# A change to a kernel

A Trainium2 kernel in Tile for eight cores. Each change is traced through the code before it is run; then its result is given, and at the end why.

## The inputs

From the reference program:

~~~python
D_MODEL = 1024
BATCH = 1
SEQ = 512
DEPTH = 1
CHUNK = 64
MIX_WIDTH = D_MODEL
HEAD_DIM = 64
ATTN_WIDTH = MIX_WIDTH // 2
RWKV_WIDTH = MIX_WIDTH - ATTN_WIDTH
ATTN_Q_HEADS = ATTN_WIDTH // HEAD_DIM
ATTN_KV_HEADS = 2
ATTN_GROUP = ATTN_Q_HEADS // ATTN_KV_HEADS
WINDOW = 128
WINDOW_CHUNKS = WINDOW // CHUNK
ROPE_THETA = 10000.0
RWKV_HEADS = RWKV_WIDTH // HEAD_DIM
RWKV_N = HEAD_DIM
D_DECAY_LORA = 32
D_AAA_LORA = 32
D_GATE_LORA = 96
D_FF = 2816
NORM_EPS = 1e-5
RWKV_GN_EPS = 64e-5
MASK_VALUE = -1e30
Q_COLS = ATTN_Q_HEADS * HEAD_DIM
KV_COLS = ATTN_KV_HEADS * HEAD_DIM
ATTN_COLS = Q_COLS + 2 * KV_COLS
RWKV_R_END = RWKV_WIDTH
RWKV_K_END = 2 * RWKV_WIDTH
RWKV_V_END = 3 * RWKV_WIDTH
RWKV_W_END = RWKV_V_END + D_DECAY_LORA
RWKV_A_END = RWKV_W_END + D_AAA_LORA
RWKV_COLS = RWKV_A_END + D_GATE_LORA
IN_COLS = ATTN_COLS + RWKV_COLS
kernel_name = "hymba_swa_sink_rwkv7_macaron"
~~~

The reference program's inputs, by name, type and shape, before any split over the cores:

~~~text
x: bfloat16 [1, 512, 1024]
ffn1_norm: bfloat16 [1024]
ffn1_w_gate: bfloat16 [1024, 2816]
ffn1_w_up: bfloat16 [1024, 2816]
ffn1_w_down: bfloat16 [2816, 1024]
mix_norm: bfloat16 [1024]
w_in: bfloat16 [1024, 2464]
attn_sinks: bfloat16 [8]
rwkv_shift_mu: bfloat16 [1696]
rwkv_w0: bfloat16 [512]
rwkv_w2: bfloat16 [32, 512]
rwkv_a0: bfloat16 [512]
rwkv_a2: bfloat16 [32, 512]
rwkv_g2: bfloat16 [96, 512]
rwkv_k_k: bfloat16 [512]
rwkv_k_a: bfloat16 [512]
rwkv_r_k: bfloat16 [8, 64]
rwkv_ln_w: bfloat16 [512]
rwkv_ln_b: bfloat16 [512]
w_out: bfloat16 [1024, 1024]
ffn2_norm: bfloat16 [1024]
ffn2_w_gate: bfloat16 [1024, 2816]
ffn2_w_up: bfloat16 [1024, 2816]
ffn2_w_down: bfloat16 [2816, 1024]
final_norm: bfloat16 [1024]
~~~

## The kernel

This version passes the check below.

~~~python
import math
from contextlib import ExitStack
import ml_dtypes
import numpy as np
import concourse.bass as bass
from concourse import mybir
BF = mybir.dt.bfloat16
F32 = mybir.dt.float32
I32 = mybir.dt.int32
ALU = mybir.AluOpType
ACTF = mybir.ActivationFunctionType
AX = ("core_a", "core_b", "hbm")
GROUPS = [list(range(8))]
D = 1024
FF = 352
MT = ((0, 128), (128, 128), (256, 96))
CDEC = 0.5 * math.exp(-0.5)
MAGIC = 1597463007.0 - 2.0**22 - 2.0**30
def input_shard_spec():
    return {
        "ffn1_w_gate": (None, AX),
        "ffn1_w_up": (None, AX),
        "ffn1_w_down": (AX, None),
        "ffn2_w_gate": (None, AX),
        "ffn2_w_up": (None, AX),
        "ffn2_w_down": (AX, None),
        "attn_sinks": (AX,),
        "rwkv_w0": (AX,),
        "rwkv_w2": (None, AX),
        "rwkv_a0": (AX,),
        "rwkv_a2": (None, AX),
        "rwkv_g2": (None, AX),
        "rwkv_k_k": (AX,),
        "rwkv_k_a": (AX,),
        "rwkv_r_k": (AX, None),
        "rwkv_ln_w": (AX,),
        "rwkv_ln_b": (AX,),
    }
def _consts():
    p = np.arange(128)
    ident = np.eye(128, dtype=np.float32)
    sel = (p[:, None] % 16 == np.arange(16)[None, :]).astype(np.float32)
    same = (p[:, None] // 64) == (p[None, :] // 64)
    strict = ((p[:, None] < p[None, :]) & same).astype(np.float32)
    incl = ((p[:, None] <= p[None, :]) & same).astype(np.float32)
    ones = np.ones((128, 128), np.float32)
    blk2 = (p[:, None] // 64 == np.arange(2)[None, :]).astype(np.float32)
    id64 = (p[:, None] % 64 == np.arange(64)[None, :]).astype(np.float32)
    cb = np.concatenate([sel, 0.25 * sel, strict, incl, ones, blk2, id64], axis=1)
    pos = np.arange(512, dtype=np.float32)
    inv = (np.float32(10000.0) ** (-np.arange(0, 64, 2, dtype=np.float32) / np.float32(64))).astype(np.float32)
    ang = (pos[:, None] * inv[None, :]).astype(np.float32)
    cos, sin = np.cos(ang), np.sin(ang)
    cos2 = np.concatenate([cos, cos], 1).T
    sin2 = np.concatenate([-sin, sin], 1).T
    cs = np.stack([cos2, sin2], 1).reshape(64, 2, 2, 2, 128).transpose(2, 3, 0, 1, 4)
    cs = cs.transpose(1, 2, 0, 3, 4).reshape(128, 512)
    smask = np.ones((128, 130), np.float32)
    smask[:, 0] = 0.0
    smask[:, 65] = 0.0
    cf = np.concatenate([cs, smask], axis=1).astype(np.float32)
    return ident.astype(ml_dtypes.bfloat16), cb.astype(ml_dtypes.bfloat16), cf
def kernel(tc, ins, outs):
    nc = tc.nc
    V, S, T, P, SY = nc.vector, nc.scalar, nc.tensor, nc.gpsimd, nc.sync
    id_np, cb_np, cf_np = _consts()
    id_d = nc.inline_tensor(id_np, name="cst_i")
    cb_d = nc.inline_tensor(cb_np, name="cst_b")
    cf_d = nc.inline_tensor(cf_np, name="cst_f")
    with tc.sbuf_pool(name="w", bufs=1) as wp, tc.sbuf_pool(name="act", bufs=2) as ap, tc.psum_pool(
        name="ps", bufs=1
    ) as pp:
        def wt(shape, dt, name, tag=None):
            return wp.tile(shape, dt, name=name, tag=tag or name)
        def st(shape, dt, name, bufs=2):
            return ap.tile(shape, dt, name=name, tag=name, bufs=bufs)
        def pmm(shape=(128, 512), dt=F32):
            return pp.tile(list(shape), dt, name="pmm", tag="mm", bufs=3)
        def psm(shape, dt=F32):
            return pp.tile(list(shape), dt, name="psm", tag="s", bufs=4)
        def pz(shape, dt=F32):
            return pp.tile(list(shape), dt, name="pz", tag="z", bufs=1)
        cb = wt([128, cb_np.shape[1]], BF, "cb")
        cf = wt([128, cf_np.shape[1]], F32, "cf")
        xt = wt([128, 4, D], BF, "xt")
        wg1, wu1 = wt([128, 8, FF], BF, "wg1"), wt([128, 8, FF], BF, "wu1")
        wd1 = wt([128, 3, D], BF, "wd1")
        xo = wt([64, D], BF, "xo")
        prm = wt([48, 128], BF, "prm")
        pr1 = wt([8, 128], BF, "pr1")
        ident = wt([128, 128], BF, "ident")
        wrkv = wt([128, 8, 3, 64], BF, "wrkv")
        wlo = wt([128, 8, 160], BF, "wlo")
        wqkv = wt([128, 8, 384], BF, "wqkv")
        lor = wt([128, 2, 128], BF, "lor")
        g2 = wt([96, 64], BF, "g2")
        lnw, lnb = wt([128, 64], BF, "lnw"), wt([128, 64], BF, "lnb")
        snk = wt([128, 1], BF, "snk")
        wout = wt([128, D], BF, "wout")
        pid = SY.partition_id()
        kvo = (pid // 4) * 64
        x3 = ins["x"][0]
        S.dma_start(out=ident[:], in_=id_d[:])
        SY.dma_start(out=xt[:, 0], in_=x3[0:128])
        S.dma_start(out=pr1[:], in_=ins["ffn1_norm"].rearrange("(a b) -> a b", b=128))
        S.dma_start(out=xt[:, 1], in_=x3[128:256])
        wg_s = ins["ffn1_w_gate"].rearrange("(o p) f -> p o f", p=128)
        wu_s = ins["ffn1_w_up"].rearrange("(o p) f -> p o f", p=128)
        for k in (0, 4):
            SY.dma_start(out=wg1[:, k : k + 4], in_=wg_s[:, k : k + 4])
            SY.dma_start(out=wu1[:, k : k + 4], in_=wu_s[:, k : k + 4])
        def load_down(dst, src):
            SY.dma_start(out=dst[:, 0:2], in_=src[0:256].rearrange("(o p) f -> p o f", p=128))
            SY.dma_start(out=dst[0:96, 2], in_=src[256:352])
        SY.dma_start(out=xt[:, 2], in_=x3[256:384])
        SY.dma_start(out=xt[:, 3], in_=x3[384:512])
        load_down(wd1, ins["ffn1_w_down"])
        SY.dma_start(out=cb[:], in_=cb_d[:])
        xv = x3.rearrange("(i t) d -> i t d", i=4)
        SY.dma_start(out=xo[:], in_=xv[:, bass.ds(pid * 16, 16)])
        w_in = ins["w_in"].rearrange("(o p) f -> p o f", p=128)
        w_r = w_in[:, :, 768:2304].rearrange("p o (j c) -> p o j c", j=3)
        SY.dma_start(out=wlo[:], in_=w_in[:, :, 2304:2464])
        for j in range(3):
            SY.dma_start(out=wrkv[:, :, j], in_=w_r[:, :, j, bass.ds(pid * 64, 64)])
        SY.dma_start(out=wqkv[:, :, 0:64], in_=w_in[:, :, bass.ds(pid * 64, 64)])
        SY.dma_start(out=wqkv[:, :, 128:192], in_=w_in[:, :, bass.ds(kvo + 512, 64)])
        SY.dma_start(out=wqkv[:, :, 256:320], in_=w_in[:, :, bass.ds(kvo + 640, 64)])
        SY.dma_start(out=cf[:], in_=cf_d[:])
        V.memset(prm[:], 0.0)
        for n, nm in enumerate(("mix_norm", "ffn2_norm", "final_norm")):
            P.dma_start(out=prm[8 * n : 8 * n + 8], in_=ins[nm].rearrange("(a b) -> a b", b=128))
        mu = ins["rwkv_shift_mu"]
        mu3 = mu[0:1536].rearrange("(a c) -> a c", a=3)
        SY.dma_start(out=prm[32:35, 0:64], in_=mu3[:, bass.ds(pid * 64, 64)])
        P.dma_start(out=prm[35:36, 0:64], in_=mu[1536:1600].unsqueeze(0))
        for n, nm in enumerate(("rwkv_w0", "rwkv_a0", "rwkv_k_k", "rwkv_k_a")):
            P.dma_start(out=prm[36 + n : 37 + n, 0:64], in_=ins[nm][:].unsqueeze(0))
        P.dma_start(out=prm[40:41, 0:64], in_=ins["rwkv_r_k"][:])
        P.dma_start(out=prm[41:42, 0:96], in_=mu[1600:1696].unsqueeze(0))
        V.memset(lor[:], 0.0)
        SY.dma_start(out=lor[0:32, 0, 0:64], in_=ins["rwkv_w2"][:])
        SY.dma_start(out=lor[32:64, 1, 0:64], in_=ins["rwkv_a2"][:])
        SY.dma_start(out=g2[:], in_=ins["rwkv_g2"][:])
        SY.dma_start(out=snk[:], in_=ins["attn_sinks"][:].partition_broadcast(128))
        SY.dma_start(out=lnw[:], in_=ins["rwkv_ln_w"][:].partition_broadcast(128))
        SY.dma_start(out=lnb[:], in_=ins["rwkv_ln_b"][:].partition_broadcast(128))
        SY.dma_start(out=wout[0:64], in_=ins["w_out"][bass.ds(pid * 64, 64)])
        SY.dma_start(out=wout[64:128], in_=ins["w_out"][bass.ds(pid * 64 + 512, 64)])
        sel1, sel4 = cb[:, 0:16], cb[:, 16:32]
        mask2 = cb[:, 32:288]
        ones = cb[:, 288:416]
        blk2 = cb[:, 416:418]
        id64 = cb[:, 418:482]
        cs = cf[:, 0:512].rearrange("p (h s t) -> p h s t", h=2, s=2)
        smask = cf[:, 512:642]
        warm = wt([128, 512], BF, "warm")
        V.memset(warm[:], 0.0)
        onesf = wt([128, 128], F32, "onesf")
        P.memset(onesf[:], 1.0)
        rc1 = wt([128, 4, D], BF, "rc1")
        rco = wt([128, 4, D], BF, "rco")
        rc2 = wt([128, 4, D], BF, "rc2")
        ha = [wt([128, 8, 8, 2, 16], BF, "ha%d" % h) for h in range(2)]
        hb = [wt([128, 8, 8, 2, 16], BF, "hb%d" % h) for h in range(2)]
        yo = [wt([128, 2, D], BF, "yo%d" % h) for h in range(2)]
        def rsqrt(x, n, scale, eps, name):
            v, y, a = st([128, n], F32, name + "v"), st([128, n], F32, name + "y"), st([128, n], F32, name + "a")
            V.tensor_scalar(
                out=v[:], in0=x, scalar1=-0.5 * scale, scalar2=-0.5 * eps, op0=ALU.mult, op1=ALU.add
            )
            V.tensor_scalar(
                out=y[:].bitcast(I32), in0=v[:].bitcast(I32), scalar1=-0.5, scalar2=MAGIC, op0=ALU.mult, op1=ALU.add
            )
            for _ in range(2):
                V.tensor_tensor(out=a[:], in0=y[:], in1=y[:], op=ALU.mult)
                V.tensor_tensor(out=a[:], in0=a[:], in1=v[:], op=ALU.mult)
                V.scalar_tensor_tensor(out=y[:], in0=a[:], scalar=1.5, in1=y[:], op0=ALU.add, op1=ALU.mult)
            return y
        with tc.collective(
            replica_groups=GROUPS,
            shared_outs=[rc1[:], rco[:], rc2[:], ha[0][:], ha[1][:], hb[0][:], hb[1][:], yo[0][:], yo[1][:]],
            sems=18,
        ) as cc:
            sems = list(cc.sems)
            def exchange(out, src, **kw):
                s = sems.pop(0)
                inc = cc.remote_dma_broadcast_einops(out, src, remote_sem=s, **kw)
                cc.wait_inc(s, inc, acquire=[out])
            pp1 = psm([128, 8], BF)
            T.transpose(pp1[:], pr1[:], ident[0:8, 0:8])
            g1 = wt([128, 8], F32, "g1")
            V.tensor_copy(g1[:], pp1[:])
            h0 = wt([128, 8, 512], BF, "h0")
            ssx = wt([128, 4], F32, "ssx")
            rx = [None, None]
            rb = [None, None]
            def x_load(i):
                pt = psm([128, 8, 128], BF)
                for k in range(8):
                    T.transpose(pt[:, k], xt[:, i, 128 * k : 128 * k + 128], ident[:])
                tk = slice(128 * i, 128 * i + 128)
                V.tensor_tensor(
                    out=h0[:, 0:5, tk],
                    in0=pt[:, 0:5],
                    in1=g1[:, 0:5].unsqueeze(2).broadcast_to([128, 5, 128]),
                    op=ALU.mult,
                )
                for k in range(5, 8):
                    S.activation(out=h0[:, k, tk], in_=pt[:, k], func=ACTF.Copy, scale=g1[:, k : k + 1])
            def x_sq(i):
                junk = st([128, D], BF, "junk", bufs=1)
                S.activation(out=junk[:], in_=xt[:, i], func=ACTF.Square, accum_out=ssx[:, i : i + 1])
            def x_norm(h):
                rx[h] = rsqrt(ssx[:, 2 * h : 2 * h + 2], 2, 1.0 / D, 1e-5, "nx")
                dg = st([128, 2, 128], F32, "dg", bufs=1)
                for i in range(2):
                    V.tensor_scalar(
                        out=dg[:, i], in0=ident[:], scalar1=rx[h][:, i : i + 1], scalar2=None, op0=ALU.mult
                    )
                prb = psm([128, 256])
                T.matmul(prb[:], lhsT=onesf[:], rhs=dg[:].rearrange("p i t -> p (i t)"), start=True, stop=True)
                rb[h] = st([128, 256], F32, "rb")
                S.copy(rb[h][:], prb[:])
            def params():
                V.tensor_copy(prm[32:41, 64:128], prm[32:41, 0:64])
                V.tensor_copy(lor[64:96, 0, 64:128], lor[0:32, 0, 0:64])
                V.tensor_copy(lor[96:128, 1, 64:128], lor[32:64, 1, 0:64])
                pps = psm([128, 48], BF)
                T.transpose(pps[:], prm[:], ident[0:48, 0:48])
                V.tensor_copy(par[:], pps[:])
                V.tensor_scalar(out=par2[:, 0:2], in0=par[:, 36:38], scalar1=0.5, scalar2=None, op0=ALU.mult)
                V.tensor_scalar(out=par2[:, 2:3], in0=par[:, 39:40], scalar1=0.5, scalar2=None, op0=ALU.mult)
                V.tensor_scalar(
                    out=par2[:, 3:4], in0=par[:, 39:40], scalar1=-1.0, scalar2=1.0, op0=ALU.mult, op1=ALU.add
                )
                V.tensor_scalar(out=par2[:, 4:5], in0=par[:, 38:39], scalar1=-0.5, scalar2=None, op0=ALU.mult)
                V.tensor_scalar(
                    out=par2[:, 5:10], in0=par[:, 32:37], scalar1=-1.0, scalar2=1.0, op0=ALU.mult, op1=ALU.add
                )
                V.tensor_scalar(
                    out=par2[:, 10:11], in0=par[:, 41:42], scalar1=-1.0, scalar2=1.0, op0=ALU.mult, op1=ALU.add
                )
                V.tensor_scalar(out=nsn[:], in0=snk[:], scalar1=-1.0, scalar2=None, op0=ALU.mult)
                V.tensor_copy(snf[:], snk[:])
                V.tensor_scalar(out=g2h[:], in0=g2[:], scalar1=0.5, scalar2=None, op0=ALU.mult)
            par, par2 = wt([128, 48], F32, "par"), wt([128, 11], F32, "par2")
            snf, nsn = wt([128, 1], F32, "snf"), wt([128, 1], F32, "nsn")
            g2h = wt([96, 64], BF, "g2h")
            gm, gf, gl = (par[:, 8 * n : 8 * n + 8] for n in range(3))
            mus = [par[:, 32 + n : 33 + n] for n in range(4)]
            mugd = par[0:96, 41:42]
            kk_p, rk_p = par[:, 38:39], par[:, 40:41]
            w0h, a0h, kah, kac, kkn = (par2[:, n : n + 1] for n in range(5))
            nus = [par2[:, 5 + n : 6 + n] for n in range(4)]
            nugd = par2[0:96, 10:11]
            xT = [wt([128, 2, 8, 32], F32, "xT%d" % n) for n in range(4)]
            def x_own():
                pxo = psm([128, 8, 64], BF)
                for k in range(8):
                    T.transpose(pxo[:, k], xo[:, 128 * k : 128 * k + 128], ident[0:64, 0:64])
                S.copy(
                    xT[0][:].rearrange("p h k c -> p k h c"),
                    pxo[:].rearrange("p k (h c) -> p k h c", h=2),
                )
            def partial(i, lhs, rhs, rc, scale=None):
                part = st([128, D], BF, "part", bufs=3)
                for n in range(2):
                    ps = pmm()
                    for j, (l, r) in enumerate(zip(lhs, rhs)):
                        T.matmul(ps[:], lhsT=l, rhs=r[:, 512 * n : 512 * n + 512], start=j == 0, stop=j == len(lhs) - 1)
                    yield 0.65
                    dst = part[:, 512 * n : 512 * n + 512]
                    if n == 0 or i % 2 == 0:
                        S.activation(out=dst, in_=ps[:], func=ACTF.Copy, scale=1.0 if scale is None else scale)
                    elif scale is None:
                        V.tensor_copy(dst, ps[:])
                    else:
                        V.tensor_scalar(out=dst, in0=ps[:], scalar1=scale, scalar2=None, op0=ALU.mult)
                exchange(rc[:, i], part[:], rearrange="R (S q) f -> S (R q) f")
            def ffn(h, rhs, wg, wu, wd, rc, norm=None):
                H = st([128, 3, 256], BF, "H")
                pss, heads = [], {}
                split = (0, 4, 8) if norm is not None and h == 0 else (0, 8)
                def gate_up(m, k0, k1):
                    o, n = MT[m]
                    for gu, w in enumerate((wg, wu)):
                        for k in range(k0, k1):
                            first = k == 0 and gu == 0
                            with ExitStack() as es:
                                if not first:
                                    es.enter_context(tc.issue_after(heads[m].ins))
                                mm = T.matmul(
                                    pss[m][:n, gu],
                                    lhsT=w[:, k, o : o + n],
                                    rhs=rhs(k),
                                    start=first,
                                    stop=k == 7,
                                    skip_group_check=True,
                                )
                            if first:
                                heads[m] = mm
                def glu(m):
                    o, n = MT[m]
                    ps = pss[m]
                    th, t = st([128, 256], F32, "th"), st([128, 256], F32, "tg")
                    gt = ps[:n, 0]
                    if norm is not None:
                        gn = st([128, 256], F32, "gn")
                        V.tensor_tensor(out=gn[:n], in0=ps[:n, 0], in1=norm[0][h][:n], op=ALU.mult)
                        gt = gn[:n]
                    S.activation(out=th[:n], in_=gt, func=ACTF.Tanh, scale=0.5)
                    V.scalar_tensor_tensor(out=t[:n], in0=th[:n], scalar=1.0, in1=gt, op0=ALU.add, op1=ALU.mult)
                    V.tensor_tensor(out=H[:n, m], in0=t[:n], in1=ps[:n, 1], op=ALU.mult)
                if len(split) == 3:
                    pss.extend(pmm([128, 2, 256]) for _ in range(3))
                    for a, b in zip(split[:-1], split[1:]):
                        if b == 8:
                            x_load(2)
                            x_load(3)
                        for m in range(3):
                            gate_up(m, a, b)
                            yield 0.86
                            if m == 2 and b == 4:
                                x_norm(0)
                            if b == 8:
                                glu(m)
                    yield "gu"
                    yield 1.7
                else:
                    for m in range(3):
                        pss.append(pmm([128, 2, 256]))
                        gate_up(m, 0, 4)
                        yield 0.86
                        gate_up(m, 4, 8)
                        yield 0.86
                        glu(m)
                for i in range(2):
                    yield from partial(
                        2 * h + i,
                        [H[:n, m, 128 * i : 128 * i + 128] for m, (o, n) in enumerate(MT)],
                        [wd[:n, m] for m, (o, n) in enumerate(MT)],
                        rc,
                        None if norm is None else norm[1][h][:, i : i + 1],
                    )
            def reduce_norm(h, rc, sel, n, gain, hdst, out_dt_name):
                ps = psm([128, 8, 2, 16])
                for i in range(2):
                    for k in range(8):
                        T.matmul(
                            ps[:, k, i], lhsT=rc[:, 2 * h + i, 128 * k : 128 * k + 128], rhs=sel, start=True, stop=True
                        )
                xn = xT[n + 1][:, h]
                V.tensor_tensor(out=xn, in0=ps[:].rearrange("p k i q -> p k (i q)"), in1=xT[n][:, h], op=ALU.add)
                sq = st([128, 8, 32], BF, "sq")
                S.activation(out=sq[:], in_=xn, func=ACTF.Square)
                xg = st([128, 8, 32], F32, "xg")
                V.tensor_tensor(out=xg[:], in0=xn, in1=gain.unsqueeze(2).broadcast_to([128, 8, 32]), op=ALU.mult)
                yield 1.2
                p2 = psm([128, 32])
                for k in range(8):
                    T.matmul(p2[:], lhsT=ones, rhs=sq[:, k], start=k == 0, stop=k == 7)
                r = rsqrt(p2[:], 32, 1.0 / D, 1e-5, "nr")
                hs = st([128, 8, 2, 16], BF, "hs")
                V.tensor_tensor(
                    out=hs[:].rearrange("p k i q -> p k (i q)"),
                    in0=xg[:],
                    in1=r[:].unsqueeze(1).broadcast_to([128, 8, 32]),
                    op=ALU.mult,
                )
                if hdst is not None:
                    exchange(hdst[:], hs[:], repeat="R p k i q -> S p R k i q")
                yield 1.6
                return hs
            St = [None]
            prev_a = [None]
            prev_g = [None]
            qk = wt([64, 2, 512], BF, "qk")
            vi = wt([128, 4, 64], BF, "vi")
            vm = wt([128, 5, 64], BF, "vm")
            zin = [wt([128, 2, 2, 64], BF, "zin%d" % h) for h in range(2)]
            bt = [wt([128, 2, 2, 64], BF, "bt%d" % h) for h in range(2)]
            kt = [wt([128, 2, 2, 64], BF, "kt%d" % h) for h in range(2)]
            lws = [wt([128, 2, 65], F32, "lws%d" % h) for h in range(2)]
            mixed = [wt([128, 2, 128], BF, "mixed%d" % h) for h in range(2)]
            def mix_init():
                for h in range(2):
                    P.memset(zin[h][:], 0.0)
                    P.memset(bt[h][:], 0.0)
                    P.memset(kt[h][:], 0.0)
                    P.memset(lws[h][:], 0.0)
                P.memset(vm[64:128, 0], 0.0)
                for a, b in ((64, 32), (96, 0), (192, 160), (224, 128)):
                    V.tensor_copy(wqkv[:, :, a : a + 32], wqkv[:, :, b : b + 32])
            def proj(h, dst, w):
                for k in range(8):
                    for i in range(2):
                        T.matmul(dst[64 * i : 64 * i + 64], lhsT=w[:, k], rhs=ha[h][:, :, k, i, :], start=k == 0, stop=k == 7)
            def mix(h):
                pr = pmm([128, 4, 128])
                mu_a = st([128, 4, 129], F32, "mu_a")
                xsh = {}
                def shift(j, nm, dt):
                    proj(h, pr[:, j], wrkv[:, :, j] if j < 3 else wlo[:, :, 0:64])
                    yield 0.5
                    S.activation(out=mu_a[:, j, 1:129], in_=pr[:, j], func=ACTF.Copy, scale=mus[j])
                    if h == 0:
                        V.memset(mu_a[0:64, j, 0:1], 0.0)
                    else:
                        V.tensor_copy(mu_a[0:64, j, 0:1], prev_a[0][64:128, j, 128:129])
                    V.tensor_copy(mu_a[64:128, j, 0:1], mu_a[0:64, j, 128:129])
                    o = st([128, 128], dt, nm)
                    V.scalar_tensor_tensor(
                        out=o[:], in0=pr[:, j], scalar=nus[j], in1=mu_a[:, j, 0:128], op0=ALU.mult, op1=ALU.add
                    )
                    return o
                wa = yield from shift(3, "wa_", BF)
                k_ = yield from shift(1, "k_", F32)
                tw = st([128, 128], BF, "tw")
                S.activation(out=tw[:], in_=wa[:], func=ACTF.Tanh)
                r_ = yield from shift(0, "r_", F32)
                v_ = yield from shift(2, "v_", BF)
                prev_a[0] = mu_a
                z = psm([128, 2, 128])
                T.matmul(z[:, 0], lhsT=lor[:, 0], rhs=tw[:], start=True, stop=True)
                T.matmul(z[:, 1], lhsT=lor[:, 1], rhs=wa[:], start=True, stop=True)
                yield 0.3
                thw, tha = st([128, 128], F32, "thw"), st([128, 128], F32, "tha")
                S.activation(out=thw[:], in_=z[:, 0], func=ACTF.Tanh, scale=0.5, bias=w0h)
                S.activation(out=tha[:], in_=z[:, 1], func=ACTF.Tanh, scale=0.5, bias=a0h)
                V.tensor_scalar(
                    out=lws[h][:, :, 1:65],
                    in0=thw[:].rearrange("p (c t) -> p c t", c=2),
                    scalar1=1.0,
                    scalar2=None,
                    op0=ALU.add,
                )
                cu = st([128, 2, 65], F32, "cu")
                V.tensor_tensor_scan(
                    out=cu[:].rearrange("p c t -> p (c t)"),
                    data0=smask,
                    data1=lws[h][:].rearrange("p c t -> p (c t)"),
                    initial=0.0,
                    op0=ALU.mult,
                    op1=ALU.add,
                )
                e_ = st([128, 2, 65], F32, "e_")
                S.activation(out=e_[:], in_=cu[:], func=ACTF.Exp, scale=-CDEC)
                ei = st([128, 128], F32, "ei")
                S.activation(
                    out=ei[:].rearrange("p (c t) -> p c t", c=2), in_=cu[:, :, 1:65], func=ACTF.Exp, scale=CDEC
                )
                pc = e_[:, :, 64:65]
                pg = pmm([128, 256])
                for k in range(8):
                    T.matmul(
                        pg[0:96],
                        lhsT=wlo[:, k, 64:160],
                        rhs=ha[h][:, :, k].rearrange("p R i q -> p i R q"),
                        start=k == 0,
                        stop=k == 7,
                    )
                mu_g = st([96, 257], F32, "mu_g")
                S.activation(out=mu_g[:, 1:257], in_=pg[0:96], func=ACTF.Copy, scale=mugd)
                if h == 0:
                    V.memset(mu_g[:, 0:1], 0.0)
                else:
                    V.tensor_copy(mu_g[:, 0:1], prev_g[0][:, 256:257])
                prev_g[0] = mu_g
                gd = st([96, 256], F32, "gd")
                V.scalar_tensor_tensor(
                    out=gd[:], in0=pg[0:96], scalar=nugd, in1=mu_g[:, 0:256], op0=ALU.mult, op1=ALU.add
                )
                sg = st([96, 256], BF, "sg")
                S.activation(out=sg[:], in_=gd[:], func=ACTF.Tanh, scale=0.5)
                yield 1.2
                def ch(t):
                    return t.rearrange("p (c t) -> p c t", c=2)
                ar = st([128, 2, 128], BF, "ar")
                bk = st([128, 2, 128], BF, "bk")
                bkd = st([128, 2, 128], BF, "bkd")
                sqk = st([128, 128], BF, "sqk")
                kc = st([128, 128], F32, "kc")
                S.activation(out=sqk[:], in_=k_[:], func=ACTF.Square, scale=kk_p)
                S.activation(out=kc[:], in_=k_[:], func=ACTF.Copy, scale=kac)
                q1, k2 = st([128, 128], F32, "q1"), st([128, 128], F32, "k2")
                V.scalar_tensor_tensor(out=q1[:], in0=tha[:], scalar=1.0, in1=k_[:], op0=ALU.add, op1=ALU.mult)
                V.scalar_tensor_tensor(out=k2[:], in0=q1[:], scalar=kah, in1=kc[:], op0=ALU.mult, op1=ALU.add)
                V.scalar_tensor_tensor(
                    out=ch(ar[:, 0]), in0=ch(k_[:]), scalar=kk_p, in1=e_[:, :, 0:64], op0=ALU.mult, op1=ALU.mult
                )
                V.tensor_tensor(out=ch(ar[:, 1]), in0=ch(r_[:]), in1=e_[:, :, 1:65], op=ALU.mult)
                V.scalar_tensor_tensor(out=bk[:, 0], in0=q1[:], scalar=kkn, in1=ei[:], op0=ALU.mult, op1=ALU.mult)
                V.tensor_tensor(out=bk[:, 1], in0=k2[:], in1=ei[:], op=ALU.mult)
                rk = st([128, 128], BF, "rk")
                V.scalar_tensor_tensor(out=rk[:], in0=r_[:], scalar=rk_p, in1=k2[:], op0=ALU.mult, op1=ALU.mult)
                V.tensor_tensor(
                    out=bkd[:].rearrange("p j (c t) -> p j c t", c=2),
                    in0=bk[:].rearrange("p j (c t) -> p j c t", c=2),
                    in1=pc.unsqueeze(1).broadcast_to([128, 2, 2, 64]),
                    op=ALU.mult,
                )
                yield 2.5
                pss = psm([128, 4])
                T.matmul(pss[:, 0:2], lhsT=sqk[:], rhs=blk2, start=True, stop=True)
                T.matmul(pss[:, 2:4], lhsT=rk[:], rhs=blk2, start=True, stop=True)
                inv, bon = st([128, 2], F32, "inv"), st([128, 2], F32, "bon")
                V.tensor_scalar(out=inv[:], in0=pss[:, 0:2], scalar1=1e-24, scalar2=None, op0=ALU.max)
                V.reciprocal(inv[:], inv[:])
                V.tensor_copy(bon[:], pss[:, 2:4])
                yield 0.2
                gbs = []
                gk = st([128, 2, 2, 128], BF, "gk")
                for i in range(2):
                    b = slice(64 * i, 64 * i + 64)
                    pgm = psm([128, 256])
                    T.matmul(pgm[:], lhsT=bk[b, 0], rhs=ar[b].rearrange("p a t -> p (a t)"), start=True, stop=True)
                    gb_ = st([128, 2, 128], BF, "gb%d" % i)
                    V.scalar_tensor_tensor(
                        out=gb_[:].rearrange("p a t -> p (a t)"),
                        in0=pgm[:],
                        scalar=inv[:, i : i + 1],
                        in1=mask2,
                        op0=ALU.mult,
                        op1=ALU.mult,
                    )
                    gbs.append(gb_)
                yield 0.6
                for i in range(2):
                    pgk = psm([128, 256])
                    b = slice(64 * i, 64 * i + 64)
                    T.matmul(pgk[:], lhsT=bk[b, 1], rhs=ar[b].rearrange("p a t -> p (a t)"), start=True, stop=True)
                    V.tensor_tensor(
                        out=gk[:, i].rearrange("p a t -> p (a t)"), in0=pgk[:], in1=mask2, op=ALU.mult
                    )
                yield 0.6
                ptk = psm([128, 4, 128], BF)
                for j, src in enumerate((ar[:, 0], v_[:], bkd[:, 0], bkd[:, 1])):
                    T.transpose(ptk[:, j], src, ident[:])
                vt = st([128, 2, 64], BF, "vt")
                S.copy(zin[h][:, :, 0], ptk[:, 0].rearrange("p (i c) -> p i c", i=2))
                S.copy(vt[:], ptk[:, 1].rearrange("p (i c) -> p i c", i=2))
                for c in range(2):
                    cs_ = slice(64 * c, 64 * c + 64)
                    V.tensor_tensor(
                        out=bt[h][cs_, :, c],
                        in0=ptk[cs_, 2].rearrange("p (i c) -> p i c", i=2),
                        in1=inv[cs_].unsqueeze(2).broadcast_to([64, 2, 64]),
                        op=ALU.mult,
                    )
                    S.copy(kt[h][cs_, :, c], ptk[cs_, 3].rearrange("p (i c) -> p i c", i=2))
                yield 0.6
                plt = psm([128, 2, 128], BF)
                for i in range(2):
                    T.transpose(plt[:, i], gbs[i][:, 0], ident[:])
                lt = st([128, 2, 128], BF, "lt")
                S.copy(lt[:], plt[:])
                lp = [(lt[:, i], gbs[i][:, 0]) for i in range(2)]
                zp = pz([128, 2, 128])
                T.matmul(
                    zp[:].rearrange("p i c -> p (i c)"),
                    lhsT=ident[:],
                    rhs=zin[h][:].rearrange("p i a c -> p (i a c)"),
                    start=True,
                    stop=False,
                    skip_group_check=True,
                )
                for i in range(2):
                    T.matmul(
                        zp[:, i, 64:128], lhsT=gk[:, i, 0], rhs=vt[:, i], start=False, stop=False, skip_group_check=True
                    )
                for lv in range(6):
                    nlp = []
                    if lv < 5:
                        for i in range(2):
                            pl = psm([128, 2, 128])
                            T.matmul(pl[:, 1], lhsT=lp[i][0], rhs=lp[i][1], start=True, stop=True)
                            if lv < 4:
                                T.matmul(pl[:, 0], lhsT=lp[i][1], rhs=lp[i][0], start=True, stop=True)
                            nl = st([128, 2, 128], BF, "lp%d" % i)
                            lo = 0 if lv < 4 else 1
                            S.copy(nl[:, lo:2], pl[:, lo:2])
                            nlp.append((nl[:, 0], nl[:, 1]))
                    zb = st([128, 2, 128], BF, "zb")
                    V.tensor_copy(zb[:], zp[:])
                    for i in range(2):
                        T.matmul(
                            zp[:, i], lhsT=lp[i][1], rhs=zb[:, i], start=False, stop=lv == 5, skip_group_check=True
                        )
                    lp = nlp
                    yield 0.9
                zf = st([128, 2, 2, 64], BF, "zf")
                V.tensor_copy(zf[:].rearrange("p i a c -> p i (a c)"), zp[:])
                yield 0.6
                pm1 = psm([128, 2, 64])
                for c in range(2):
                    for i in range(2):
                        T.matmul(
                            pm1[64 * i : 64 * i + 64, c], lhsT=zf[:, i, 0], rhs=bt[h][:, i, c], start=True, stop=True
                        )
                m1 = st([128, 2, 64], BF, "m1")
                for c in range(2):
                    V.scalar_tensor_tensor(
                        out=m1[:, c], in0=id64, scalar=pc[:, c], in1=pm1[:, c], op0=ALU.mult, op1=ALU.add
                    )
                pq = psm([128, 128])
                for i in range(2):
                    ib = slice(64 * i, 64 * i + 64)
                    T.matmul(pq[ib], lhsT=zf[:, i, 0], rhs=gbs[i][:, 1], start=True, stop=False)
                    T.matmul(pq[ib], lhsT=ident[:, ib], rhs=ar[:, 1], start=False, stop=True)
                qt = st([128, 128], BF, "qt")
                S.copy(qt[:], pq[:])
                yield 0.6
                states = []
                s_in = St[0]
                for n in range(4):
                    i, c = n // 2, n % 2
                    ib = slice(64 * i, 64 * i + 64)
                    ob = slice(64, 128) if n in (1, 2) else slice(0, 64)
                    states.append(s_in)
                    if h == 1 and n == 3:
                        break
                    pst = psm([128, 64])
                    T.matmul(pst[ob], lhsT=bt[h][:, i, c], rhs=zf[:, i, 1], start=True, stop=False)
                    T.matmul(pst[ob], lhsT=kt[h][:, i, c], rhs=vt[:, i], start=False, stop=s_in is None)
                    if s_in is not None:
                        T.matmul(pst[ob], lhsT=m1[ib, c], rhs=s_in[ib], start=False, stop=True)
                    s_out = st([128, 64], BF, "St", bufs=6)
                    V.tensor_copy(s_out[ob], pst[ob])
                    s_in = s_out
                    yield 0.6
                St[0] = s_in
                pgg = psm([128, 2, 64])
                for i in range(2):
                    T.matmul(pgg[:, i], lhsT=sg[:, 128 * i : 128 * i + 128], rhs=g2h[:], start=True, stop=False)
                    T.matmul(pgg[:, i], lhsT=ones[0:96], rhs=g2h[:], start=False, stop=True)
                gg = st([128, 2, 64], F32, "gg")
                S.copy(gg[:], pgg[:])
                t2 = st([128, 2, 64], F32, "t2")
                P.tensor_tensor(out=t2[:], in0=vt[:], in1=bon[:].unsqueeze(2).broadcast_to([128, 2, 64]), op=ALU.mult)
                P.tensor_tensor(out=t2[:], in0=t2[:], in1=lnb[:].unsqueeze(1).broadcast_to([128, 2, 64]), op=ALU.add)
                mv, yn = st([128, 2, 2], F32, "mv"), st([128, 2, 64], F32, "yn")
                pys = []
                for i in range(2):
                    ib = slice(64 * i, 64 * i + 64)
                    py = psm([128, 64])
                    pys.append(py)
                    T.matmul(py[:], lhsT=gbs[i][:, 1], rhs=zf[:, i, 1], start=True, stop=False, skip_group_check=True)
                    T.matmul(py[:], lhsT=gk[:, i, 1], rhs=vt[:, i], start=False, stop=False, skip_group_check=True)
                    for c in range(2):
                        s_c = states[2 * i + c]
                        if s_c is not None:
                            T.matmul(
                                py[64 * c : 64 * c + 64],
                                lhsT=qt[ib, 64 * c : 64 * c + 64],
                                rhs=s_c[ib],
                                start=False,
                                stop=True,
                                skip_group_check=True,
                            )
                    yield 0.3
                    bs = st([128, 6], F32, "bs")
                    V.bn_stats(bs[:], py[:])
                    V.bn_aggr(mv[:, i], bs[:])
                rs = rsqrt(mv[:, :, 1], 2, 1.0, 64e-5, "gn")
                for i in range(2):
                    V.tensor_scalar(
                        out=yn[:, i],
                        in0=pys[i][:],
                        scalar1=mv[:, i, 0:1],
                        scalar2=rs[:, i : i + 1],
                        op0=ALU.subtract,
                        op1=ALU.mult,
                    )
                V.tensor_tensor(
                    out=yn[:], in0=yn[:], in1=lnw[:].unsqueeze(1).broadcast_to([128, 2, 64]), op=ALU.mult
                )
                V.tensor_tensor(out=yn[:], in0=yn[:], in1=t2[:], op=ALU.add)
                V.tensor_tensor(out=mixed[h][:, :, 64:128], in0=yn[:], in1=gg[:], op=ALU.mult)
                yield 3.5
            def attn(h):
                pq = pmm([128, 2, 2, 128])
                for a in range(2):
                    for s in range(2):
                        o = 128 * a + 64 * s
                        proj(h, pq[:, a, s], wqkv[:, :, o : o + 64])
                        yield 0.5
                pv = psm([128, 128])
                proj(h, pv[:], wqkv[:, :, 256:320])
                yield 0.5
                vT = st([128, 128], BF, "vT")
                S.copy(vT[:], pv[:])
                ro = st([128, 2, 2, 128], BF, "ro")
                V.tensor_tensor(
                    out=ro[:], in0=pq[:], in1=cs[:, h].unsqueeze(1).broadcast_to([128, 2, 2, 128]), op=ALU.mult
                )
                yield 0.6
                pvt = psm([128, 2, 64], BF)
                T.transpose(pvt[:].rearrange("p i c -> p (i c)"), vT[:], ident[:])
                S.copy(vi[:, 2 * h : 2 * h + 2], pvt[:])
                S.copy(vm[0:64, 2 * h : 2 * h + 2], pvt[0:64])
                S.copy(vm[64:128, 2 * h + 1 : 2 * h + 3], pvt[64:128])
                yield 0.6
                pqk = psm([128, 2, 2, 128])
                for a in range(2):
                    for i in range(2):
                        for s in range(2):
                            T.matmul(
                                pqk[0:64, a, i],
                                lhsT=ident[:, 64 * i : 64 * i + 64],
                                rhs=ro[:, a, s],
                                start=s == 0,
                                stop=s == 1,
                            )
                S.copy(
                    qk[:, :, 256 * h : 256 * h + 256].rearrange("p a (i t) -> p a i t", i=2), pqk[0:64]
                )
                for i in range(2):
                    yield 0.7
                    it = 2 * h + i
                    psc = psm([128, 128])
                    o = 128 * it
                    T.matmul(psc[0:64, 0:64], lhsT=qk[:, 0, o : o + 64], rhs=qk[:, 1, o : o + 64], start=True, stop=True)
                    if it > 0:
                        T.matmul(
                            psc[0:64, 64:128], lhsT=qk[:, 0, o : o + 64], rhs=qk[:, 1, o - 64 : o], start=True, stop=True
                        )
                    else:
                        V.memset(psc[0:64, 64:128], -1e30)
                    T.matmul(
                        psc[64:128, :], lhsT=qk[:, 0, o + 64 : o + 128], rhs=qk[:, 1, o : o + 128], start=True, stop=True
                    )
                    mx, nm = st([128, 1], F32, "mx"), st([128, 1], F32, "nm")
                    V.reduce_max(out=mx[:], in_=psc[:], axis=mybir.AxisListType.X)
                    V.tensor_scalar(out=nm[:], in0=mx[:], scalar1=-0.125, scalar2=nsn[:], op0=ALU.mult, op1=ALU.min)
                    pe, den, es = st([128, 128], BF, "pe"), st([128, 1], F32, "den"), st([128, 1], F32, "es")
                    S.activation(out=pe[:], in_=psc[:], func=ACTF.Exp, scale=0.125, bias=nm[:], accum_out=den[:])
                    S.activation(out=es[:], in_=snf[:], func=ACTF.Exp, bias=nm[:])
                    V.tensor_tensor(out=den[:], in0=den[:], in1=es[:], op=ALU.add)
                    V.reciprocal(den[:], den[:])
                    yield 1.4
                    ppt = psm([128, 128], BF)
                    T.transpose(ppt[:], pe[:], ident[:])
                    pT = st([128, 128], BF, "pT")
                    S.copy(pT[:], ppt[:])
                    yield 0.5
                    po = psm([128, 64])
                    T.matmul(po[0:64], lhsT=pT[:, 0:64], rhs=vm[:, it], start=True, stop=True)
                    T.matmul(po[64:128], lhsT=pT[:, 64:128], rhs=vi[:, it], start=True, stop=True)
                    V.tensor_scalar(
                        out=mixed[h][:, i, 0:64], in0=po[:], scalar1=den[:], scalar2=None, op0=ALU.mult
                    )
            def w_out(h):
                for i in range(2):
                    pm = psm([128, 128], BF)
                    T.transpose(pm[:], mixed[h][:, i], ident[:])
                    yield 0.3
                    mt = st([128, 128], BF, "mt")
                    S.copy(mt[:], pm[:])
                    yield from partial(2 * h + i, [mt[:]], [wout[:]], rco)
            def final(h):
                hs = yield from reduce_norm(h, rc2, sel4, 2, gl, None, "y")
                pf = psm([32, 1024], BF)
                for k in range(8):
                    T.transpose(pf[:, 128 * k : 128 * k + 128], hs[:, k].rearrange("p i q -> p (i q)"), ident[:])
                ys = st([32, D], BF, "ys")
                S.copy(ys[:, 0:512], pf[:, 0:512])
                V.tensor_copy(ys[:, 512:1024], pf[:, 512:1024])
                exchange(yo[h][:], ys[:], repeat="R (i q) f -> S (R q) i f", sizes={"i": 2, "q": 16})
                for i in range(2):
                    SY.dma_start(out=outs[0][0][256 * h + 128 * i : 256 * h + 128 * i + 128], in_=yo[h][:, i])
            def r0(h):
                return lambda k: h0[:, k, 256 * h : 256 * h + 256]
            def r2(h):
                return lambda k: hb[h][:, :, k].rearrange("p R i q -> p i R q")
            def setup():
                x_sq(2)
                x_sq(3)
                x_norm(1)
                x_own()
                yield 0.1
                params()
                mix_init()
                yield 0.1
            def load2():
                SY.dma_start(out=wg2[:], in_=ins["ffn2_w_gate"].rearrange("(o p) f -> p o f", p=128))
                load_down(wd2, ins["ffn2_w_down"])
                SY.dma_start(out=wu2[:], in_=ins["ffn2_w_up"].rearrange("(o p) f -> p o f", p=128))
                yield 0.1
            def run(jobs):
                end, clock, live = {}, {}, {}
                todo = dict(jobs)
                while todo or live:
                    for name in list(todo):
                        deps, make = todo[name]
                        if all(d in end for d, _ in deps):
                            clock[name] = max([end[d] + w for d, w in deps], default=0.0)
                            live[name] = make()
                            del todo[name]
                    name = min(live, key=lambda n: clock[n])
                    try:
                        dt = next(live[name])
                        if isinstance(dt, str):
                            end[name + dt] = clock[name]
                        else:
                            clock[name] += dt
                    except StopIteration:
                        end[name] = clock[name]
                        del live[name]
            for i in range(14):
                pw = pmm()
                T.matmul(pw[:], lhsT=warm[:, 0:128], rhs=warm[:], start=True, stop=True)
            x_load(0)
            x_load(1)
            x_sq(0)
            x_sq(1)
            jobs = {
                "f10": ((), lambda: ffn(0, r0(0), wg1, wu1, wd1, rc1, (rb, rx))),
                "setup": ((("f10gu", 0.0),), setup),
                "f11": ((("f10gu", 0.1),), lambda: ffn(1, r0(1), wg1, wu1, wd1, rc1, (rb, rx))),
                "n0": ((("f10", 1.6),), lambda: reduce_norm(0, rc1, sel4, 0, gm, ha[0], "a")),
                "load2": ((("f11", 0.0),), load2),
                "m0": ((("n0", 0.8), ("f11", 0.0)), lambda: mix(0)),
                "t0": ((("n0", 3.0), ("f11", 2.0)), lambda: attn(0)),
                "n1": ((("f11", 2.2),), lambda: reduce_norm(1, rc1, sel4, 0, gm, ha[1], "a")),
                "m1": ((("n1", 1.5),), lambda: mix(1)),
                "t1": ((("n1", 3.5), ("t0", 0.0)), lambda: attn(1)),
                "o0": ((("m0", 0.0), ("t0", 0.0)), lambda: w_out(0)),
                "b0": ((("o0", 2.0),), lambda: reduce_norm(0, rco, sel1, 1, gf, hb[0], "b")),
                "o1": ((("m1", 0.0), ("t1", 0.0)), lambda: w_out(1)),
                "b1": ((("o1", 2.0),), lambda: reduce_norm(1, rco, sel1, 1, gf, hb[1], "b")),
                "f20": ((("b0", 1.0),), lambda: ffn(0, r2(0), wg2, wu2, wd2, rc2)),
                "f21": ((("b1", 1.0), ("f20", 0.0)), lambda: ffn(1, r2(1), wg2, wu2, wd2, rc2)),
                "y0": ((("f20", 2.0),), lambda: final(0)),
                "y1": ((("f21", 2.0),), lambda: final(1)),
            }
            wd2 = wt([128, 3, D], BF, "wd2", "xt")
            wg2 = wt([128, 8, FF], BF, "wg2")
            wu2 = wt([128, 8, FF], BF, "wu2")
            with tc.manual_schedule(engines={mybir.EngineType.PE}):
                run(jobs)
~~~

## The check

Each version is built for the chip and then run in the instruction-level simulator with its race detector on. The run must end, and the outputs must be finite and agree with the reference within bounds. A version can fail by a data race, a semaphore race, a deadlock, NaN or inf, wrong values, a read of memory that it has not written, or a refusal by the build. The simulator fills memory that was never written with NaN and refuses most reads of bytes that still belong to an earlier tile. Tile gives a tile its slot at its first write; tiles of one tag take their slots in the order in which the code first writes them, while other ready work may be reordered; a deadlock over slots is found when the kernel is built.

## Change 1, to the kernel above

~~~diff
--- before.py
+++ after.py
@@ -271,14 +271,14 @@
                         T.matmul(ps[:], lhsT=l, rhs=r[:, 512 * n : 512 * n + 512], start=j == 0, stop=j == len(lhs) - 1)
                     yield 0.65
                     dst = part[:, 512 * n : 512 * n + 512]
-                    if n == 0 or i % 2 == 0:
+                    if n == 0 or i % 2 == 0 or scale is not None:
                         S.activation(out=dst, in_=ps[:], func=ACTF.Copy, scale=1.0 if scale is None else scale)
                     elif scale is None:
                         V.tensor_copy(dst, ps[:])
                     else:
                         V.tensor_scalar(out=dst, in0=ps[:], scalar1=scale, scalar2=None, op0=ALU.mult)
                 exchange(rc[:, i], part[:], rearrange="R (S q) f -> S (R q) f")
-            def ffn(h, rhs, wg, wu, wd, rc, norm=None):
+            def ffn(h, rhs, wg, wu, wd, rc, norm=None, wait=None):
                 H = st([128, 3, 256], BF, "H")
                 pss, heads = [], {}
                 split = (0, 4, 8) if norm is not None and h == 0 else (0, 8)
@@ -322,7 +322,11 @@
                             gate_up(m, a, b)
                             yield 0.86
                             if m == 2 and b == 4:
+                                x_sq(2)
+                                x_sq(3)
                                 x_norm(0)
+                                x_norm(1)
+                                x_own()
                             if b == 8:
                                 glu(m)
                     yield "gu"
@@ -335,6 +339,10 @@
                         gate_up(m, 4, 8)
                         yield 0.86
                         glu(m)
+                        yield "m%d" % m
+                        if m == 0 and wait is not None:
+                            yield (wait,)
+                    yield 0.9
                 for i in range(2):
                     yield from partial(
                         2 * h + i,
@@ -391,7 +399,7 @@
                     P.memset(lws[h][:], 0.0)
                 P.memset(vm[64:128, 0], 0.0)
                 for a, b in ((64, 32), (96, 0), (192, 160), (224, 128)):
-                    V.tensor_copy(wqkv[:, :, a : a + 32], wqkv[:, :, b : b + 32])
+                    P.tensor_copy(wqkv[:, :, a : a + 32], wqkv[:, :, b : b + 32])
             def proj(h, dst, w):
                 for k in range(8):
                     for i in range(2):
@@ -774,11 +782,6 @@
             def r2(h):
                 return lambda k: hb[h][:, :, k].rearrange("p R i q -> p i R q")
             def setup():
-                x_sq(2)
-                x_sq(3)
-                x_norm(1)
-                x_own()
-                yield 0.1
                 params()
                 mix_init()
                 yield 0.1
@@ -788,7 +791,7 @@
                 SY.dma_start(out=wu2[:], in_=ins["ffn2_w_up"].rearrange("(o p) f -> p o f", p=128))
                 yield 0.1
             def run(jobs):
-                end, clock, live = {}, {}, {}
+                end, clock, live, hold = {}, {}, {}, {}
                 todo = dict(jobs)
                 while todo or live:
                     for name in list(todo):
@@ -797,17 +800,22 @@
                             clock[name] = max([end[d] + w for d, w in deps], default=0.0)
                             live[name] = make()
                             del todo[name]
-                    name = min(live, key=lambda n: clock[n])
+                    name = min((n for n in live if hold.get(n) is None or hold[n] in end), key=lambda n: clock[n])
+                    if hold.get(name) is not None:
+                        clock[name] = max(clock[name], end[hold.pop(name)])
+                        continue
                     try:
                         dt = next(live[name])
-                        if isinstance(dt, str):
+                        if isinstance(dt, tuple):
+                            hold[name] = dt[0]
+                        elif isinstance(dt, str):
                             end[name + dt] = clock[name]
                         else:
                             clock[name] += dt
                     except StopIteration:
                         end[name] = clock[name]
                         del live[name]
-            for i in range(14):
+            for i in range(6):
                 pw = pmm()
                 T.matmul(pw[:], lhsT=warm[:, 0:128], rhs=warm[:], start=True, stop=True)
             x_load(0)
@@ -816,8 +824,8 @@
             x_sq(1)
             jobs = {
                 "f10": ((), lambda: ffn(0, r0(0), wg1, wu1, wd1, rc1, (rb, rx))),
-                "setup": ((("f10gu", 0.0),), setup),
-                "f11": ((("f10gu", 0.1),), lambda: ffn(1, r0(1), wg1, wu1, wd1, rc1, (rb, rx))),
+                "setup": ((("f11m1", 0.0),), setup),
+                "f11": ((("f10gu", 0.0),), lambda: ffn(1, r0(1), wg1, wu1, wd1, rc1, (rb, rx), "f10")),
                 "n0": ((("f10", 1.6),), lambda: reduce_norm(0, rc1, sel4, 0, gm, ha[0], "a")),
                 "load2": ((("f11", 0.0),), load2),
                 "m0": ((("n0", 0.8), ("f11", 0.0)), lambda: mix(0)),
~~~

### Trace

**Step 1. The hunks, in order.**
- `partial`: with a `scale`, the n == 1, odd-i evacuation moves from Vector to Scalar. It touches `part` and tag "mm".
- `ffn` gains `wait=None`.
- `ffn`, split path: `x_sq(2)`, `x_sq(3)`, `x_norm(1)`, `x_own()` are called at m == 2, b == 4. They touch `ssx`, `junk`, `dg`, `rx`, `rb`, tag "s" and `xT[0]`.
- `ffn`, plain path: `yield "m%d" % m`, a hold after m == 0, and `yield 0.9` after the m loop.
- `mix_init`: four `wqkv` copies move from Vector to GpSimd.
- `setup` loses the four calls and one yield; it keeps `params()` and `mix_init()`.
- `run` gains `hold`.
- Warm matmuls: 14 become 6.
- Jobs: `setup` now depends on "f11m1"; `f11` starts at "f10gu" + 0.0 and passes "f10" as `wait`.

**Step 2. The evacuation in `partial`.** Is `S.activation(out=dst, in_=ps[:], func=ACTF.Copy, scale=scale)` legal here? `scale` is `rx[h][:, i:i+1]`, a [128,1] fp32 SBUF operand. ScalarE reads PSUM and takes a per-partition scale, and the i = 0 branch has this same form of operands. The output is bf16 in SBUF, so the PSUM rule on narrow writes does not apply. Legal.

**Step 3. The moved norm calls.** Do both `x_norm` results survive? Names "nxv", "nxy", "nxa" have two buffers and there are two generations, so `rx[0]` and `rx[1]` each keep a slot. "rb" also has two. "dg" has one: the second `dg` waits for the first `prb` matmul, which precedes it in code order. `ssx[:, 2:4]` is written by `x_sq(2)` and `x_sq(3)` before `x_norm(1)` reads it. Both read `xt`, loaded by `SY.dma_start(out=xt[:, 2]...)` and `xt[:, 3]`. `wd2`, which shares tag "xt", is first written in `load2`, after f11.

**Step 4. PSUM tag "s" in that segment.** First writes are in order prb(0), prb(1), pxo, then pt for `x_load(2)` and `x_load(3)`, over four slots. pxo is 8·64·2 = 1024 bytes and pt is 2048 bytes, each within one bank. The fifth tile waits for an earlier one's reader, such as `S.copy(rb[h][:], prb[:])`, which needs nothing later on the PE. No cycle. `xT[0]` is written by `x_own` here, before `reduce_norm` with n = 0 reads it.

**Step 5. GpSimd copies.** `P.tensor_copy(wqkv[:, :, a:a+32], wqkv[:, :, b:b+32])` stays in SBUF. Ranges (64..96 from 32..64), (96..128 from 0..32), (192..224 from 160..192), (224..256 from 128..160) do not overlap. Each core copies its own partitions, so the Trainium skill's warning about GpSimd cores reading another core's partitions is not met.

**Step 6. The hold in `run`.** Can `min` see an empty set? f11 is held on "f10" while f10 is live and unheld, so f10 remains eligible. After `end["f10"]` exists, f11's clock becomes the larger of the two, and `hold.pop` removes the entry. It terminates.

**Step 7. Clocks, run by hand.** f10 has six yields of 0.86, so 5.16 at "gu": `end["f10gu"]` = 5.16. f11 becomes live at 5.16. f10 is earlier in `live`, so it steps first: `yield 1.7` gives 6.86.
- f11 emits gate_up(0,0,4), giving 6.02; then gate_up(0,4,8), giving 6.88.
- f10 at 6.86 emits its first partial matmuls, giving 7.51.
- f11 at 6.88 runs glu(0), marks "f11m0" = 6.88, then yields `("f10",)` and is held.
- f10 goes 8.16, 8.81, 9.46, and ends: `end["f10"]` = 9.46.

At the mm tag, f11's m = 0 tile is released by glu(0), emitted before the hold, so three slots suffice for f10's four partial tiles.

**Step 8. Which comes first after 9.46, n0 or setup?** n0 has `(("f10", 1.6),)`, so its clock is 11.06. f11 resumes at 9.46: gate_up(1,0,4) gives 10.32; gate_up(1,4,8) gives 11.18. The marker comes after the second yield and `glu(m)`, so "f11m1" can be set only when f11 is resumed at 11.18. At this point the live set holds n0 at 11.06 and f11 at 11.18, and `min` takes n0. `setup` is still in `todo`, since "f11m1" is not in `end`.

**Step 9. What does n0's first segment read?** It runs to `yield 1.2`, and contains
`V.tensor_tensor(out=xg[:], in0=xn, in1=gain.unsqueeze(2).broadcast_to([128, 8, 32]), op=ALU.mult)`.
`gain` is `gm`, which is `par[:, 0:8]`. The only writer of `par` is `V.tensor_copy(par[:], pps[:])` in `params()`, called only from `setup`. So the read is emitted before any write of `par`. Dependencies follow emission order, so the later copy is ordered after this read rather than before it. The gain bytes have never been written under that name; `par` does not even have a slot by a first write.

**Step 10. Can the margin be misread?** Both times hang on `end["f10"]` = E: n0 starts at E + 1.6 and "f11m1" falls at E + 1.72, because f11's own 6.88 is below E. The gap of 0.12 is far above rounding. The added `yield 0.9` lies in the plain branch after the m loop, so it delays neither. Before the change `setup` hung on "f10gu" and ran `params()` long before n0. The order of emission is fixed on every schedule.

**Step 11. The remaining places.** m0 needs n0 and f11, so it starts after `setup`; its reads of `par2`, `lor` and `zin` come later than their writes. t0 likewise finds `wqkv` copied. Fewer warm matmuls change only timing. Only `gm` in n0 is reached early.

**Step 12. Weighing.** The certain fault is n0 reading `par[:, 0:8]` before `params()` is emitted. The NaN fill would spread into `xg`, `hs` and `ha[0]`, but the unwritten read itself is met earlier, whether the builder or the simulator reports it. The forecast is a read of never-written memory.

Verdict before the run: it reads memory that it has not written, or goes out of bounds (chance of passing: 4 in 100).

### Result

The version read memory that it had not written, or went out of bounds.

~~~text
concourse.bass_interp.WorkerFailure: Worker process crashed during simulation: 2 (exit code 1), 3 (exit code 1), 4 (exit code 1), 5 (exit code 1), 6 (exit code 1), 7 (exit code 1), 8 (exit code 1)
Worker 2 raised RuntimeError: Attempt to read data for sbuf tensor par_189 (id: 39) accessed memory that's uninitialized
(The other workers' errors are in this exception's `raised`, and on stderr.)
~~~

## Trying a fix

Step 9 found this fault: the message's `par_189` is `par`, read as `gm` by `n0` at 11.06 before `setup`, moved to "f11m1" at 11.18, emits `params()`. `n0` must depend on `setup`; this keeps the new start of `setup` and also covers `m0` and `t0`.

~~~diff
--- before.py
+++ after.py
@@ -827,5 +827,5 @@
                 "setup": ((("f11m1", 0.0),), setup),
                 "f11": ((("f10gu", 0.0),), lambda: ffn(1, r0(1), wg1, wu1, wd1, rc1, (rb, rx), "f10")),
-                "n0": ((("f10", 1.6),), lambda: reduce_norm(0, rc1, sel4, 0, gm, ha[0], "a")),
+                "n0": ((("f10", 1.6), ("setup", 0.0)), lambda: reduce_norm(0, rc1, sel4, 0, gm, ha[0], "a")),
                 "load2": ((("f11", 0.0),), load2),
                 "m0": ((("n0", 0.8), ("f11", 0.0)), lambda: mix(0)),
~~~

`setup` starts at 11.18 and ends at 11.28, so `n0` starts at 11.28, after `params()` is emitted. `n0` ends at 14.08, and `m0` still starts with the end of f11 at 16.40. No job waits in a circle, and the eighteen exchanges keep their count. The remaining risk is a second fault hidden by the first, in the hold or the GpSimd copies, but steps 5 and 6 hold. Chance of passing: 88 in 100.

The patched version passed the check.

The run confirms that `("setup", 0.0)` on `n0` closes the read; the patched version was not run on a chip. It cures the fault. `n0` now also comes after `mix_init()`, of which it reads nothing, and starts at 11.28 instead of 11.06. `n1` reads `gm` too, yet still reaches `setup` only through clock values: the same dependency could be named there. No run tested the hold or the GpSimd copies alone.

## Why change 1 failed

The rule comes from the code: between jobs, only `deps`, and in the changed `run` a hold, guarantee that a producer is emitted first; clock values merely happen to order the rest. Before the change, `("f10gu", 0.0)` put `setup` at 5.16. The fault would reach a chip too (not run): `xg` for half 0 would be scaled by whatever SBUF held, and that reaches `ha[0]`.

The trace in hindsight. Step 8 decided it, with step 9 naming the bytes; both hold. The sums behind step 8 hold on a recount: 6 × 0.86 = 5.16, then 6.86 + 4 × 0.65 = 9.46, and a gap of 1.72 − 1.6 = 0.12.

Step 12 left open "whether the builder or the simulator reports it"; the message shows a simulator worker doing so. The patched version keeps every hunk of the change, so in the simulator the places that the trace closed hold together.

To carry over. When a change re-times a job in a list ordered by estimated clocks, list the tiles that it shares with other jobs and check that each job that reads one reaches the job that writes it through its dependencies, directly or by way of other jobs; where it does not, run the clocks by hand up to the first read.
